# A change to a kernel

A Trainium2 kernel in raw Bass. Each change is traced through the code before it is run; then its result is given, and at the end why.

## The inputs

From the reference program:

~~~python
D_MODEL = 1024
BATCH = 1
SEQ = 512
DEPTH = 2
CTX_LEN = 256
GRID_W = 64
HEAD_DIM = 64
N_HEADS_A = (D_MODEL // 2) // HEAD_DIM
N_KV_A = N_HEADS_A // 4
GQA_GROUP = N_HEADS_A // N_KV_A
WINDOW = 128
BLOCK = 128
BAND = BLOCK + 2 * WINDOW
CONV_CH = D_MODEL // 4
CONV_W = 3
DIFF_DIM = 32
N_HEADS_C = (D_MODEL // 4) // (2 * DIFF_DIM)
N_EXPERTS = 16
EXPERT_FF = D_MODEL
CAPACITY_FACTOR = 2
ROPE_THETA = 10000.0
EPS = 1e-6
NEG_INF = -1e30
A_Q = N_HEADS_A * HEAD_DIM
A_KV = N_KV_A * HEAD_DIM
C_QK = N_HEADS_C * 2 * DIFF_DIM
C_V = N_HEADS_C * 2 * DIFF_DIM
PROJ_SPLITS = (A_Q, A_KV, A_KV, CONV_CH, CONV_CH, CONV_CH, C_QK, C_QK, C_V)
PROJ_DIM = A_Q + 2 * A_KV + 3 * CONV_CH + 2 * C_QK + C_V
MIX_DIM = A_Q + CONV_CH + C_V
kernel_name = 'hybrid_parallel_heads_ec_moe_dit'
_drawn_inputs = setup_inputs
def setup_inputs(seed: int = 0) -> dict:
    key = jax.random.key(seed)
    ks = jax.random.split(key, 20)
    D = D_MODEL
    f32 = jnp.float32
    def nrm(k, shape, s):
        return jax.random.normal(k, shape, f32) * s
    return {
        'x': nrm(ks[0], (BATCH, SEQ, D), 1.0),
        'c': nrm(ks[1], (BATCH, D), 1.0),
        'ctx': nrm(ks[2], (BATCH, CTX_LEN, D), 1.0),
        'c_ctx': nrm(ks[3], (D,), 1.0),
        'w_ada': nrm(ks[4], (DEPTH, D, 6 * D), 0.5 * D ** -0.5),
        'b_ada': nrm(ks[5], (DEPTH, 6 * D), 0.02),
        'norm1': 1.0 + nrm(ks[6], (DEPTH, D), 0.02),
        'norm2': 1.0 + nrm(ks[7], (DEPTH, D), 0.02),
        'w_in': nrm(ks[8], (DEPTH, D, PROJ_DIM), D ** -0.5),
        'w_out': nrm(ks[9], (DEPTH, MIX_DIM, D), MIX_DIM ** -0.5),
        'attn_sink': nrm(ks[10], (DEPTH, N_HEADS_A), 0.5),
        'conv_w': nrm(ks[11], (DEPTH, CONV_W, CONV_CH), CONV_W ** -0.5),
        'diff_lambda': nrm(ks[12], (DEPTH, 4, DIFF_DIM), 0.1),
        'diff_subln': 1.0 + nrm(ks[13], (DEPTH, 2 * DIFF_DIM), 0.02),
        'router': nrm(ks[14], (DEPTH, D, N_EXPERTS), D ** -0.5),
        'w_gate': nrm(ks[15], (DEPTH, N_EXPERTS, D, EXPERT_FF), D ** -0.5),
        'w_up': nrm(ks[16], (DEPTH, N_EXPERTS, D, EXPERT_FF), D ** -0.5),
        'w_down': nrm(ks[17], (DEPTH, N_EXPERTS, EXPERT_FF, D), EXPERT_FF ** -0.5),
        'norm_final': 1.0 + nrm(ks[18], (D,), 0.02),
    }
def setup_inputs(seed=0):
    import zlib
    import numpy as np
    out = dict(_drawn_inputs(seed))
    spreads = {}
    factors = {'norm1': 5.367,
     'norm2': 6.235,
     'attn_sink': 8.0,
     'diff_subln': 190.915,
     'norm_final': 23.819,
     'diff_lambda': 2.739}
    for name, (base, spread) in spreads.items():
        noise = np.random.default_rng([zlib.crc32(name.encode()), seed]).standard_normal(out[name].shape)
        drawn = base * np.exp(spread * noise) if base else spread * noise
        out[name] = __import__('jax').numpy.asarray(drawn.astype(out[name].dtype))
    for name, factor in factors.items():
        out[name] = (out[name] * factor).astype(out[name].dtype)
    return out
~~~

## The kernel

This version passes the check below. Parts that the changes do not touch are left out, as marked.

~~~python
import math
from contextlib import ExitStack
import numpy as np
import concourse.bass as bass
from concourse import mybir
F32 = mybir.dt.float32
F32R = mybir.dt.float32r
BF16 = mybir.dt.bfloat16
U32 = mybir.dt.uint32
ALU = mybir.AluOpType
ACT = mybir.ActivationFunctionType
AX_X = mybir.AxisListType.X
# ... lines 13 to 22 left out
CAPACITY_FACTOR = 2
# ... lines 24 to 52 left out
def build_program(nc, x, ctx, w_ada, w_adat, w_ahead, c_rows, w_in, w_out, router, w_gate, w_up, w_down, norm_final, small_in, rope, numbers, out):
    DEPTH, D = w_adat.shape[0], x.shape[2]
# ... lines 55 to 57 left out
    SEQ, CTX = x.shape[1], ctx.shape[1]
    NX, NC = SEQ // P, CTX // P
    NB = NX + NC
    T = NB * P
    KD = D // P
    NE = router.shape[3]
    F = w_gate.shape[5]
    KF = F // P
    CAPX, CAPC = CAPACITY_FACTOR * SEQ // NE, CAPACITY_FACTOR * CTX // NE
    CAP = CAPX + CAPC
# ... lines 68 to 73 left out
    assert (CAPX, CAPC) == (64, 32)
# ... lines 75 to 78 left out
    def sem(name):
        return es.enter_context(nc.semaphore(name))
    res = nc.dram_tensor("residual", (T, D), F32, kind="Internal").ap()
    xnd = nc.dram_tensor("normed_rows", (T, D), F32, kind="Internal").ap()
# ... lines 83 to 86 left out
    BIG = 7680
    def area(off, *dims):
        n = int(np.prod(dims))
        ap = arena[:, off:off + n]
        if len(dims) == 2:
            ap = ap.rearrange("p (a b) -> p a b", a=dims[0])
        return ap
# ... lines 94 to 96 left out
    qT = area(BIG, 4, T)
    kTd = area(BIG + 3072, 2, T)
    v_sb = area(BIG + 4608, NB, P)
    qd = [area(BIG + 5376, 2, T), ring[:, 9, 0:2 * T].rearrange("p (c m) -> p c m", c=2)]
    vd_sb = area(BIG + 6912, NB, 256)
    kd = area(BIG + 8448, 4, T // 2)
    KEY_HALVES = [(0, 1, 4), (2, 3, 5)]
    NPROB = 6
    prob = [area(BIG + 9984 + 769 * n, 769) for n in range(NPROB)]
    PT = [area(BIG + 14598, 6, P), area(BIG + 15366, 6, P)]
    PT += [ring[:, 11, 768 * n:768 * n + 768].rearrange("p (a m) -> p a m", a=6) for n in range(2)]
    dout = ring[:, 10, 0:2 * T].rearrange("p (c m) -> p c m", c=2)
    WK = BIG + 14592
# ... lines 110 to 115 left out
    PADX, PADC = SEQ + 2, CTX + 2
    upad = area(BIG + 16134, 2, PADX + PADC)
    n_x = [area(BIG + at, D) for at in (7424, 8448, 10240)]
    n_n = [area(BIG + 11264 + D * n, D) for n in range(2)]
    n_j = area(BIG + 5376, D)
    AHEAD = 2
    ahead = area(BIG + 9472, AHEAD * P)
    ahead_no = area(BIG + 9728, AHEAD * P)
    o_x = [area(BIG + D * n, D) for n in range(3)]
    o_n = [area(BIG + 3072 + D * n, D) for n in range(2)]
    o_h = [area(BIG + 5120 + D * n, 8, P) for n in range(2)]
    g1row = [area(BIG + 7168, D), area(BIG + 8192, D)]
    o_t = area(BIG + 9216, D)
    held = [area(8192 + D * t, D) for t in range(NX)]
    h_n = [area(BIG + 9216 - D * n, D) for n in range(2)]
    MOE1 = BIG + 5120
    onehot = area(BIG + 4608, NX * P)
    spare = [area(MOE1 + 1536, D), area(MOE1, D)]
    xg = [area(BIG + 10240, D), area(MOE1 + 1536, D)]
    sg = [area(BIG + 12032, F), area(MOE1 + 2560, 512)]
    hrow = [area(BIG + 13056, F), area(MOE1 + 3072, 512)]
    yg = [area(BIG + 14080, D), area(MOE1 + 3584, 512)]
    work = [area(BIG + 16384, 2 * P), area(MOE1 + 4096, 2 * P)]
    g2row = [area(BIG + 16640, D), area(MOE1 + 4352, 512)]
    fgain = area(BIG + 16384, D)
# ... lines 141 to 147 stand in the diff
    LATE = [SLOT * n for n in range(6)]
    EXTRA = [LATE, [BIG + 10240, BIG + 12288, BIG + 14336] + LATE[0:4]]
    EARLY = [0, 3]
    assert DEPTH == 2
# ... lines 152 to 158 left out
    eps = sb("eps", [P, 1])
# ... lines 160 to 174 left out
    stat = sb("stat", [P, 3, NB])
    smx = sb("smx", [P, 3, 8])
    rout = sb("rout", [P, DEPTH, KD, 2 * NE])
    aff = sb("aff", [P, NB, NE])
    affm = sb("affm", [P, 2, NB])
    afft = sb("afft", [P, 2, 96])
    vals = sb("vals", [LISTS, CAPX])
    idx = sb("idx", [LISTS, CAPX], U32)
    vpad = sb("vpad", [LISTS, P])
    ipad = sb("ipad", [LISTS, P])
    high = sb("high", [P, 2 * NE])
# ... lines 186 to 196 left out
    rootx = sb("rootx", [P, 1])
    perch = sb("perch", [1, 5, 2])
    psum = es.enter_context(nc.psum_tensor("psum", [P, 4096], F32))
    def bank(b, n=512, off=0):
        return psum[:, b * 512 + off:b * 512 + off + n]
# ... lines 202 to 214 left out
    AHEAD_UNITS = w_ahead.shape[1]
    assert 4 * HEAD_GROUPS == 2 * AHEAD_UNITS == 4 * NX
# ... lines 217 to 226 left out
            plan(("winC", l, tile), win_all[6 + tile:7 + tile])
        plan(("wout", l), wout_units(l))
        turn = RING + len(EXTRA[l])
        plan(("exp", l), [None for m in range(UNITS_E * NE) if m % turn < RING])
# ... lines 231 to 236 stand in the diff
    s_crow = sem("c_rows_loaded")
    s_crs = sem("c_rows_silu")
    s_crd = sem("silu_row_stored")
    s_mod = sem("mod_complete")
# ... lines 241 to 244 left out
    def long_place(l, m):
# ... lines 246 to 250 left out
        at = EXTRA[l][x]
        if l == 0:
            return arena[:, at:at + SLOT], extra_landed[EARLY[1] + x], 16 * (turn + 1)
        loads = len(range(RING + x - EARLY[1], UNITS_E * NE, TURN[0])) if x >= EARLY[1] else 0
        return arena[:, at:at + SLOT], extra_landed[x], 16 * (turn + 1 + loads)
# ... lines 256 to 267 left out
        before = sum(len(range(u % LONG_SLOTS, LONG_UNITS, LONG_SLOTS)) for j in range(l))
# ... lines 269 to 286 left out
    dch = sem("dve_chain")
# ... lines 288 to 304 left out
    def dlink(e, ins):
        chains["d"] += 1
        ins.then_inc(dch, 1)
        e.wait_ge(dch, chains["d"])
# ... lines 309 to 316 left out
    def nq(l):
        return NB if l < DEPTH - 1 else NX
# ... lines 319 to 377 left out
        return sum(ends(ks) for _, _, ks in conv_plan(l)[:max(i, 0)])
    def reader_before(l, i):
        mine = set(ATT[l][i].pt)
        return max([st.pair + 1 for st in ATT[l][:i] if mine & set(st.pt)], default=0)
# ... lines 382 to 388 stand in the diff
        s |= dict.fromkeys("pa pb".split(), NB - 1)
        s |= dict.fromkeys("rope ropeb".split(), NX)
        s |= dict.fromkeys("qe qde x1 ort orc oxn ot od oa lp lc lg".split(), n)
# ... lines 392 to 398 left out
        s |= dict.fromkeys("asub aexp aff aT pad rows ri".split(), len(list_groups(l)))
# ... lines 400 to 402 left out
        both = l < DEPTH - 1
# ... lines 404 to 410 left out
        s |= {f"stn{j}": 16 * len(range(j, n, 2)) for j in range(2)}
# ... lines 412 to 473 left out
    def _(sp):
        def load(n):
            if n >= RING:
                sp.wait_ge(free, spent(n) - RING + 1)
            src, k = units[n]
            sp.dma_start(slot(n, k), src).then_inc(landed[n % RING], 16)
        def load_long_ada(l, u):
            if u >= LONG_SLOTS:
                sp.wait_ge(*long_summed(l, u - LONG_SLOTS + 1))
            sp.dma_start(long_slot(l, u % LONG_SLOTS), w_adat[l, u]).then_inc(long_landed[u % LONG_SLOTS], 16)
        n = 0
        sp.dma_start(small[:], small_in[:, 0:SMALL]).then_inc(s_cload, 16)
        for l in range(DEPTH):
            base = where[("exp", l)]
            while n < base:
                if l and n == where[("winA", l)] + 3:
                    sp.wait_ge(*LS[l - 1]("sc", 16 * NE))
                    sp.wait_ge(*LS[l - 1]("sk", 16 * NE))
                    for j in range(AHEAD, 3):
                        sp.dma_start(n_x[j], res[toks(j), :]).then_inc(lead_in[j], 16)
                    for j in range(AHEAD, 3):
                        sp.wait_ge(*rows_landed(l, j))
                if n == where[("winD", l)]:
                    sp.wait_ge(free, spent(where[("winC", l, 0)] + LONG_SLOTS) - RING + 1)
                    if l == 0:
                        sp.dma_start(long_slot(l, LONG_SLOTS),
                                     c_rows.rearrange("(a s) k -> a s k", a=1).broadcast_to([P, 2, D])).then_inc(s_crow, 16)
                    else:
                        sp.wait_ge(s_crd, 16)
                        sp.dma_start(c_row(l, 0), silu_row[0:1, :].broadcast_to([P, D])).then_inc(s_crow, 16)
                    for u in range(2):
                        load_long_ada(l, u)
                if n == where[("winC", l, 0)]:
                    for u in range(2, LONG_UNITS):
                        load_long_ada(l, u)
                    sp.wait_ge(*long_summed(l, LONG_UNITS))
                    if l == 0:
                        sp.wait_ge(s_crd, 16)
                if l == DEPTH - 1 and n == where[("wout", l)] + 3:
                    sp.wait_ge(*LS[l]("S", 8 * nq(l)))
# ... lines 514 to 516 left out
            sp.wait_ge(*LS[l]("AV", 6 * nq(l)))
            sp.wait_ge(*LS[l]("dnorm", 2 * nq(l)))
            def load_long(which, expert, m0):
                for q in range(4):
                    m = m0 + q
                    dst, sem_of, _ = long_place(l, m)
                    if m < RING:
                        sp.wait_ge(free, spent(base) + m + 1 - RING)
                    elif m >= TURN[l]:
                        sp.wait_ge(free, spent(base) + m + 1 - TURN[l])
# ... lines 527 to 532 stand in the diff
                            for j in range(2):
                                sp.wait_ge(*LS[l](f"stn{j}", 16 * len(range(j, nq(l), 2))))
                    sp.dma_start(dst.rearrange("p (k n) -> p k n", k=2), wv[which][expert, q]).then_inc(sem_of, 16)
            m = 0
# ... lines 537 to 543 left out
        for t in range(NX):
            sp.wait_ge(f_out, t + 1)
            sp.dma_start(out[0, toks(t), :], held[t]).then_inc(s_end, 16)
        sp.wait_ge(s_end, 16 * NX)
    @block.gpsimd
    def _(pool):
# ... lines 550 to 553 left out
        pool.memset(eps[:], EPS)
# ... lines 555 to 575 left out
        for l in range(DEPTH):
# ... lines 577 to 594 left out
            def load_ahead(u):
                if u >= AHEAD_SLOTS:
                    pool.wait_ge(ahead_sum, 4 * (u - AHEAD_SLOTS + 1))
                pool.dma_start(ahead_w[u % AHEAD_SLOTS], w_ahead[0, u]).then_inc(ahead_landed[u % AHEAD_SLOTS], 16)
            for st in ATT[l]:
                if st.kind == "D":
# ... lines 601 to 603 left out
                    pool.tensor_scalar(p0, p0, smx[:, 2, u % 8:u % 8 + 1], None, ALU.mult).then_inc(L["first"], 1)
            tq = nq(l) * P
            pool.wait_ge(*L("mix", 2 * nq(l)))
            pool.tensor_tensor(sqd[:, :, 0:tq], dout[:, :, 0:tq], dout[:, :, 0:tq], ALU.mult).then_inc(L["dsq"], 1)
# ... lines 608 to 613 left out
            else:
                pool.wait_ge(s_crd, 16)
                pool.dma_start(ahead_c, silu_row.rearrange("(a s) k -> a s k", a=1).broadcast_to([P, 2, D])
                               ).then_inc(s_ahead_c, 16)
                for u in range(AHEAD_SLOTS):
                    load_ahead(u)
            for t in range(nq(l)):
                if l < DEPTH - 1:
# ... lines 622 to 639 stand in the diff
                pool.dma_start(fgain, norm_final.rearrange("(a n) -> a n", a=1).broadcast_to([P, D])
                               ).then_inc(s_nf, 16)
                pool.wait_ge(*L("lg", nq(l)))
                pool.dma_start(modrow[:], numbers.broadcast_to([P, SEQ])).then_inc(s_num, 16)
            pool.wait_ge(*L("ri", 1))
            plink(pool, pool.tensor_copy(gidx[0:CAPX, :], iT[0:CAPX, 0:1]))
            halves_of = res.rearrange("t (h n) -> (t h) n", h=2)
            quarters_of = res.rearrange("t (j n) -> (t j) n", j=4)
            def gather():
                pool.indirect_dma_start(out=xg[l][0:n_tok, :], out_offset=None, in_=xnd,
# ... lines 650 to 658 stand in the diff
                                        ).then_inc(L["gat"], 16)
                pool.wait_ge(*L("gl", 16))
            else:
                gather()
# ... lines 663 to 675 left out
            pool.sem_inc(L["yf"], 1)
            def idle(n):
                return pool.tensor_tensor(perch[:, n, :], perch[:, 4, :], perch[:, 4, :], ALU.add)
            def add_latent():
                pool.indirect_dma_start(out=halves_of,
                                        out_offset=bass.IndirectOffsetOnAxis(ap=sidx[:, 0:1], axis=0),
                                        in_=yg[l][:, 0:512], in_offset=None, compute_op=ALU.add
                                        ).then_inc(L["sc"], 16)
            def add_context():
                pool.indirect_dma_start(out=quarters_of,
                                        out_offset=bass.IndirectOffsetOnAxis(ap=sidx[:, 1:2], axis=0),
# ... lines 687 to 726 left out
    def _(act):
# ... lines 728 to 734 left out
        act.activation(lam2[:], lam2[:], ACT.Exp).then_inc(s_lam, 1)
        act.wait_ge(s_const, 1)
        for l in range(DEPTH):
            L = LS[l]
            def squared(t):
# ... lines 740 to 742 left out
                alink(act, act.activation(n_j, n_x[t % 3], ACT.Square, accum_out=stat[:, 0, t:t + 1]))
                act.activation(stat[:, 1, t:t + 1], stat[:, 0, t:t + 1], ACT.Sqrt, bias=eps[:], scale=1.0 / D
# ... lines 745 to 784 left out
            for i in range(NB + 1):
                if i < NB:
# ... lines 787 to 793 left out
                    act_last = act.activation(stat[:, 0, t:t + 1], eps[:], ACT.Copy)
# ... lines 795 to 806 left out
            def exponent(st, x):
# ... lines 808 to 814 left out
                act.activation(p, scored(st, x), ACT.Exp,
                               bias=smx[:, 0, u % 8:u % 8 + 1], accum_out=smx[:, 1, u % 8:u % 8 + 1]
                               ).then_inc(L["exp"], 1)
            for i in range(len(steps) + 2):
                j, part, ks = conv_piece(l, i - 1)
                if ends(ks) and j < 2:
                    act.wait_ge(*conv_done(l, j, part))
                    at, n = (1, SEQ) if part == "main" else (PADX + 1, CTX)
                    act.activation(upad[:, j, at:at + n], bank(6, n), ACT.Copy).then_inc(L["ce"], 1)
# ... lines 824 to 826 left out
                if i >= 2:
# ... lines 828 to 831 left out
                    for x, buf in enumerate(st.pt):
                        at, n = turned_at(st, x), len(st.blocks)
                        ins = act.activation(PT[buf][:, 0:n, :],
                                             psum[:, at:at + n * P].rearrange("p (a m) -> p a m", a=n), ACT.Copy)
                    ins.then_inc(L["c4"], 1)
# ... lines 837 to 845 stand in the diff
                    act.wait_ge(*L(f"stn{t % 2}", 16 * (t // 2)))
                alink(act, act.activation(row_n(l, t), row_x(l, t), ACT.Square, accum_out=stat[:, 0, t:t + 1]))
                act.activation(stat[:, 1, t:t + 1], stat[:, 0, t:t + 1], ACT.Sqrt, bias=eps[:], scale=1.0 / D
# ... lines 849 to 857 stand in the diff
                for k in range(4, 8):
                    ins = act.activation(o_h[t % 2][:, k, :], bank(5, P, (k - 4) * P), ACT.Identity,
                                         bias=mod[:, l, 24 + k, s:s + 1], scale=acol[:, l, 1, k, s:s + 1])
                ins.then_inc(L["oa"], 1)
# ... lines 862 to 866 left out
            act.wait_ge(*L("asub", len(list_groups(l))))
            act.activation(aff[:, b0:b1, :], aff[:, b0:b1, :], ACT.Exp).then_inc(L["aexp"], 1)
            act.wait_ge(*L("gx", 2 if l == DEPTH - 1 else 3))
            n_col = 512 if l == DEPTH - 1 else 768
            if l == DEPTH - 1:
# ... lines 872 to 877 stand in the diff
            for e, _ in body_experts(act):
                silu(e, unit_no(l, e, UP) if isinstance(e, int) and e == 0
                     else unit_no(l, e, GATE + 4 - UNITS_E))
            silu(NE - 1, unit_no(l, NE - 1, GATE + 4 - UNITS_E))
            act.activation(rootx[:], eps[:], ACT.Sqrt)
        for t in range(NX):
            act.wait_ge(f_sum, t + 1)
            alink(act, act.activation(spare[t % 2], held[t], ACT.Square, accum_out=stat[:, 0, t:t + 1]))
            act.activation(stat[:, 1, t:t + 1], stat[:, 0, t:t + 1], ACT.Sqrt, bias=eps[:], scale=1.0 / D
                           ).then_inc(f_rms, 1)
    @block.tensor
    def _(pe):
# ... lines 890 to 892 left out
        def ada_mm(gi, at=0):
# ... lines 894 to 896 left out
            for h in range(2):
                n = where[("ada", l, g)] + h
                arrive(pe, n)
                for j in range(4):
                    ins = mm(psum[32 * j:32 * j + 32, at:at + 512], cs[:, 4 * h + j, :], slot(n, 4)[:, j, :], start=h == 0,
# ... lines 902 to 920 left out
        for l in range(DEPTH):
# ... lines 922 to 1058 left out
            def turn(st):
# ... lines 1060 to 1064 left out
                for x in range(len(st.pt)):
                    at = turned_at(st, x)
# ... lines 1067 to 1118 left out
            def second_gates():
                pe.wait_ge(*L("x1", nq(l) - 1))
                for k in range(KD):
                    r0, c0 = 64 * (k // 4), (k % 4) * P
                    ins = mm(psum[r0:r0 + CAPX, c0:c0 + P], mod[:, l, 40 + k, 0:1].broadcast_to([P, CAPX]),
                             ident[:], start=True, stop=True)
                if not last:
                    for k in range(KD):
                        r0, c0 = 32 * (k // 2), 512 + (k % 2) * P
                        ins = mm(psum[r0:r0 + CAPC, c0:c0 + P], mod[:, l, 40 + k, 1:2].broadcast_to([P, CAPC]),
# ... lines 1129 to 1134 left out
            def mixed_rows(t, ks):
                for k in ks:
                    if t == 0 and k % 2 == 0:
                        arrive(pe, wo + k // 2)
                    for n in range(2):
                        ins = mm(bank(2 * (t % 2) + n), mixc(k)[:, toks(t)], slot(wo + k // 2, 2)[:, k % 2, n * 512:(n + 1) * 512],
                                 start=k == 0, stop=k == KD - 1)
                    if t == nq(l) - 1 and k % 2 == 1:
                        ins.then_inc(free, 1)
                if t < nq(l) - 1 and ks[-1] == KD - 1:
                    ins.then_inc(L["po"], 1)
# ... lines 1146 to 1166 left out
            def logits(t):
                pe.wait_ge(*L("lc", t + 1))
                if t == NX:
                    pe.wait_ge(*L("asub", 1))
                mm(bank(6, NE, t * NE), lgpart[t % 2], sel[:], start=True, stop=True).then_inc(L["lg"], 1)
            def turn_lists(g):
                rows = list_groups(l)[g][2][-1] + NE
                pe.wait_ge(*L("aff", g + 1))
                for b in range(2):
                    ins = tr(psum[0:rows, LISTS_AT + b * P:LISTS_AT + (b + 1) * P], afft[:, b, 0:rows], ident[:])
                ins.then_inc(L["aT"], 1)
# ... lines 1178 to 1184 stand in the diff
            for i in range(nq(l) + 1):
# ... lines 1186 to 1198 stand in the diff
                    logit_parts(i - 1)
                if i < nq(l):
                    mixed_rows(i, range(6, 8))
                if i >= 1:
                    logits(i - 1)
            if last:
# ... lines 1205 to 1211 stand in the diff
            def turn_rows(e):
                pe.wait_ge(*L("gat", e * 16 + 16))
                rows, step = (CAPX, CAPX) if last else (CAP, P)
                for k in range(KD):
                    ins = tr(bank(0, rows, k * step), xg[l][0:rows, k * P:(k + 1) * P], ident[0:rows, 0:rows])
                ins.then_inc(L["xt"], 1)
            def product(e, m0, b, lhs, lhs_c, between=None):
                for q in range(4):
# ... lines 1220 to 1223 left out
                    for kk in range(2):
# ... lines 1225 to 1230 left out
                        else:
                            for n in range(2):
                                for g in range(2):
                                    r0 = 64 * n + 32 * g
                                    ins = mm(psum[r0:r0 + 32, b * 512:(b + 1) * 512], lhs(k)[:, 32 * g:32 * g + 32],
# ... lines 1236 to 1245 left out
            def latent_in(par):
                return lambda k: xs[l][par][:, k, 0:CAPX]
            def context_in(par):
                return lambda k: xs[l][par][:, k, CAPX:CAP]
# ... lines 1250 to 1253 left out
            def part_of(e, m0, b, lhs, latents, before=None):
                for q in range(4):
# ... lines 1256 to 1259 left out
                    for kk in range(2):
                        k = 2 * q + kk
                        w = weights[:, kk * D:(kk + 1) * D]
                        for j in range(4):
                            r0, n, g = 32 * j, j // 2, j % 2
                            if latents:
                                ins = mm(psum[r0:r0 + 32, b * 512:(b + 1) * 512], lhs(k)[:, 32 * g:32 * g + 32],
                                         w[:, n * 512:(n + 1) * 512], start=k == 0, stop=k == KD - 1)
                            else:
                                ins = mm(psum[r0:r0 + 32, (b + 1) * 512:(b + 1) * 512 + 256], lhs(k),
# ... lines 1270 to 1273 left out
            def turn_context():
                pe.wait_ge(*L("gat", 16))
                for k in range(KD):
                    ins = tr(bank(0, CAPC, k * P + CAPX), xg[l][CAPX:CAP, k * P:(k + 1) * P], ident[CAPX:CAP, CAPX:CAP])
# ... lines 1278 to 1283 left out
            else:
                pe.wait_ge(*L("gl", 16))
                for k in range(KD):
                    ins = tr(bank(0, CAPX, k * P), xg[l][0:CAPX, k * P:(k + 1) * P], ident[0:CAPX, 0:CAPX])
# ... lines 1288 to 1290 left out
                part_of(0, GATE0, 2, latent_in(0), True, lambda q: slots_across(1) if q == 3 else None)
# ... lines 1292 to 1344 left out
    def _(dve):
        tt, ts, stt = dve.tensor_tensor, dve.tensor_scalar, dve.scalar_tensor_tensor
# ... lines 1347 to 1350 left out
        for j in range(4):
            dve.memset(spread[32 * j:32 * j + 32, 3:4], float(4 * SEQ + j))
        dlink(dve, dve.memset(halves[:], 0.0))
# ... lines 1354 to 1356 left out
        for l in range(DEPTH):
            ts(sublc[:, l:l + 1], pack[:, 60 + l:61 + l], 1.0 - lam_init(l), None, ALU.mult)
        dve.wait_ge(s_lamr, 16)
        lv = lamr.rearrange("p (a two d) -> p a two d", two=2, d=DIFF)
        dlink(dve, tt(lamp[:].rearrange("p l j d -> p (l j) d"), lv[:, :, 0, :], lv[:, :, 1, :], ALU.mult))
# ... lines 1362 to 1364 left out
        for l in range(DEPTH):
            stt(nlam[:, l:l + 1], lam2[:, l, 1:2], lam_init(l), lam2[:, l, 0:1], ALU.subtract, ALU.subtract)
# ... lines 1367 to 1372 left out
        def ada_col(gi, b=1):
# ... lines 1374 to 1376 left out
            dlink(dve, dve.tensor_reduce(modsum[:], parts[:, :, 0:2, :], axis=AX_X, op=ALU.add))
# ... lines 1378 to 1382 left out
        def norm_scales(l, which, n):
            c0, n0 = (8, 32)[which], 16 + 16 * which + 8 * l
            stt(acol[:, l, which, :, 0:n], mod[:, l, c0:c0 + 8, 0:n], 1.0,
                pack[:, n0:n0 + 8].unsqueeze(2).broadcast_to([P, 8, n]), ALU.add, ALU.mult).then_inc(s_norm[which], 1)
        def long_sums(l, first, count):
            n = long_streams(l)
            for o in range(first, first + count):
# ... lines 1390 to 1398 left out
                stt(products[:, o % 3, :], long_slot(l, u % LONG_SLOTS)[:, j, :], 1.0, c_row(l, s), ALU.mult, ALU.mult,
# ... lines 1400 to 1406 left out
        def ahead_sums(u):
            if u == 0:
                dve.wait_ge(s_ahead_c, 16)
            dve.wait_ge(ahead_landed[u % AHEAD_SLOTS], 16 * (u // AHEAD_SLOTS + 1))
            for o in range(4 * u, 4 * u + 4):
# ... lines 1412 to 1418 stand in the diff
                m = mod[:, 1, 0:2 * AHEAD_UNITS, :]
                tt(m, m, bcol[:, 1, 0:2 * AHEAD_UNITS].unsqueeze(2).broadcast_to([P, 2 * AHEAD_UNITS, 2]), ALU.add
                   ).then_inc(s_ahead_mod, 1)
                dve.wait_ge(s_ahead_mod, 1)
                norm_scales(1, 0, 2)
        def normed(l, t):
            L = LS[l]
            dve.wait_ge(*L("rt", t + 1))
            dlink(dve, dve.reciprocal(stat[:, 2, t:t + 1], stat[:, 1, t:t + 1]))
            if t >= 2:
                dve.wait_ge(*L("nt", t - 1))
            ts(n_n[t % 2], n_x[t % 3], stat[:, 2, t:t + 1], None, ALU.mult).then_inc(L["xn"], 1)
# ... lines 1431 to 1436 left out
        def swap_sin(src, n, dim, tab, tmp):
# ... lines 1438 to 1442 left out
            for w in range(2):
                tt(t4[:, :, :, w, :], s4[:, :, :, 1 - w, :],
                   S4[:, :, w, :].unsqueeze(1).broadcast_to([P, n, 2, h]), ALU.mult)
            return tab[:, 0:dim]
        for l in range(DEPTH):
# ... lines 1448 to 1451 left out
            for i in range(NB + 2):
                if i < NB:
                    t, s = i, stream(i)
                    dve.wait_ge(*L("nt", t + 1))
                    for k in range(4):
                        ins = ts(hT[:, k, toks(t)], bank(0, P, k * P), acol[:, l, 0, k, s:s + 1], mod[:, l, k, s:s + 1],
                                 ALU.mult, ALU.add)
# ... lines 1459 to 1462 left out
                if 1 <= i <= NB and i - 1 < NX:
# ... lines 1464 to 1471 left out
                    dlink(dve, tt(rq[t % 2].rearrange("p (h d) -> p h d", d=HEAD),
                                  bank(2 + t % 2).rearrange("p (h d) -> p h d", d=HEAD),
                                  C.unsqueeze(1).broadcast_to([P, HW, HEAD]), ALU.mult))
                    dlink(dve, tt(rq[t % 2], rq[t % 2], rtmp, ALU.add))
# ... lines 1476 to 1479 left out
                    dlink(dve, tt(k_out, k_in, C.unsqueeze(1).broadcast_to([P, NKV, HEAD]), ALU.mult))
# ... lines 1481 to 1490 left out
            for i in range(NB + 1):
                long_sums(l, sum(LONG_A[l]) + sum(LONG_D[l][:i]), LONG_D[l][i])
                if i < NX:
# ... lines 1494 to 1501 left out
                    dlink(dve, tt(rq[t % 2].rearrange("p (g d) -> p g d", d=DIFF),
# ... lines 1503 to 1505 left out
                if i >= 1:
                    t = i - 1
                    dve.wait_ge(*L("tb", t + 1))
                    h, at = key_place(t)
# ... lines 1510 to 1524 left out
            def mixed(st):
# ... lines 1526 to 1530 left out
                if gain_chunk(l, st):
                    t, cc = gain_chunk(l, st)
                    stt(hT[:, 6 + cc, toks(t)], dout[:, cc, toks(t)], sublc[:, l:l + 1], psum[:, a0 + P:a0 + 2 * P],
                        ALU.mult, ALU.mult).then_inc(L["dnorm"], 1)
                dve.tensor_copy((dout[:, st.n // 2, :] if st.kind == "D" else mixc(st.n))[:, toks(st.b)],
                                psum[:, a0:a0 + P]).then_inc(L["mix"], 1)
# ... lines 1537 to 1558 left out
            for i in range(len(steps) + 4):
# ... lines 1560 to 1564 left out
                if i >= 6 and sums_here(l, steps[i - 6]):
                    dve.wait_ge(*L("drt", 1))
                    dve.reciprocal(dms[:, 2, 0:nq(l)], dms[:, 1, 0:nq(l)]).then_inc(L["dsr"], 1)
                if 1 <= i <= len(steps):
# ... lines 1569 to 1572 left out
                    dve.reciprocal(smx[:, 2, u:u + 2], smx[:, 1, u:u + 2]).then_inc(L["rc"], 1)
                    dve.wait_ge(*L("rc", st.i + 1))
                    if st.kind == "D":
                        r = smx[:, 2, u + 1:u + 2]
                        tt(r, r, nlam[:, l:l + 1], ALU.mult).then_inc(L["rl"], 1)
                    else:
                        ts(p0, p0, smx[:, 2, u:u + 1], None, ALU.mult)
                        ts(p1, p1, smx[:, 2, u + 1:u + 2], None, ALU.mult).then_inc(L["scaled"], 1)
# ... lines 1581 to 1583 left out
                if 1 <= i <= len(steps) and steps[i - 1].kind == "D":
# ... lines 1585 to 1589 left out
                    stt(p0, p1, smx[:, 2, u + 1:u + 2], p0, ALU.mult, ALU.add).then_inc(L["scaled"], 1)
# ... lines 1591 to 1599 left out
            def shifted(g):
                b0, b1 = list_groups(l)[g][0:2]
                lgt = bank(6, (b1 - b0) * NE, b0 * NE).rearrange("p (b e) -> p b e", e=NE)
                dve.wait_ge(*L("lg", b1))
                dlink(dve, dve.tensor_reduce(affm[:, 0, b0:b1], lgt, axis=AX_X, op=ALU.max))
                tt(aff[:, b0:b1, :], lgt, per_block(0, b0, b1), ALU.subtract).then_inc(L["asub"], 1)
            def affinities(g):
                b0, b1 = list_groups(l)[g][0:2]
                dve.wait_ge(*L("aexp", g + 1))
                dlink(dve, dve.tensor_reduce(affm[:, 0, b0:b1], aff[:, b0:b1, :], axis=AX_X, op=ALU.add))
                dlink(dve, dve.reciprocal(affm[:, 1, b0:b1], affm[:, 0, b0:b1]))
                for b in range(b0, b1, 2):
                    ins = tt(afft[:, :, 16 * b:16 * b + NE], aff[:, b:b + 2, :],
                             affm[:, 1, b:b + 2].unsqueeze(2).broadcast_to([P, 2, NE]), ALU.mult)
                ins.then_inc(L["aff"], 1)
# ... lines 1615 to 1617 left out
            def lists_in(g):
                rows = list_rows(g)
                dve.wait_ge(*L("aT", g + 1))
                if last:
                    dve.wait_ge(*L("stn0", 16 * len(range(0, nq(l), 2))))
                ins = dve.tensor_copy(work[l][rows, 0:2 * P], psum[rows, LISTS_AT:LISTS_AT + 2 * P])
                if g == 0:
                    ins.then_inc(L["li"], 1)
                    dve.wait_ge(*L("li", 1))
                else:
                    dlink(dve, ins)
            def best_eight(g, r):
                rows = list_rows(g)
                wk = work[l][rows, 0:2 * P]
                v8, i8 = vals[rows, 8 * r:8 * r + 8], idx[rows, 8 * r:8 * r + 8]
                dlink(dve, dve.max(v8, wk))
                dlink(dve, dve.max_index(i8, v8, wk))
                if 8 * r + 8 < list_groups(l)[g][3]:
                    dlink(dve, dve.match_replace(wk, v8, wk, -1.0))
            def copies(ap, n):
                return ap.unsqueeze(1).broadcast_to([NE, P // n, n])
            def slots_out(g):
                for pad, lists in ((vpad, vals), (ipad, idx)):
                    if g == 0:
                        dve.tensor_copy(pad[0:NE, :].rearrange("p (h c) -> p h c", h=2), copies(lists[0:NE, :], CAPX))
                        ins = ts(pad[32:48, :].rearrange("p (h c) -> p h c", h=2), copies(lists[32:48, ::-1], CAPX),
                                 float(2 * P) if pad is ipad else 0.0, None, ALU.add)
                    else:
# ... lines 1646 to 1656 stand in the diff
                dlink(dve, tt(token[:], high[:, NE:2 * NE], apart[:], ALU.add))
                dve.tensor_copy(iT[0:CAPX, :], token[0:CAPX, :]).then_inc(L["ri"], 1)
                tt(gT[:, 0, :], low_v, high[:, 0:NE], ALU.max)
                ts(jT[:, 0, :], token[:], spread[:, 0:1], spread[:, 1:2], ALU.mult, ALU.add)
                dve.wait_ge(*L("ri", 1))
            def context_placed():
                dve.wait_ge(*L("rows", 2))
                ts(cidx[:], ctx_i[0:CAPC, 0:1], float(SEQ), None, ALU.add)
                ts(iT[CAPX:CAP, :], ctx_i[CAPX:CAP, :], float(SEQ), None, ALU.add).then_inc(L["ri"], 1)
                dve.tensor_copy(gT[:, 1, :], ctx_v)
                ts(jT[:, 1, :], ctx_i, spread[:, 2:3], spread[:, 3:4], ALU.mult, ALU.add)
# ... lines 1668 to 1670 left out
            for t in range(nq(l)):
                s = stream(t)
                dve.wait_ge(*done_o(l, t))
                dve.wait_ge(*L(f"ox{t % 3}", 16 * (t // 3 + 1)))
# ... lines 1675 to 1695 stand in the diff
                for k in range(4):
                    ins = ts(o_h[t % 2][:, k, :], bank(4, P, k * P), acol[:, l, 1, k, s:s + 1],
# ... lines 1698 to 1718 stand in the diff
                dve.tensor_copy(gT[:, 1, :], token[:])
            parts = [(0, 0, CAPX)] if last else [(0, 0, CAPX), (1, CAPX, CAP)]
            turned = psum[:, 0:512 if last else 1024].rearrange("p (k m) -> p k m", k=8)
            def rows_in(e, par):
                dve.wait_ge(*L("xt", e + 1))
                for s, a, b in parts:
                    ins = tt(xs[l][par][:, :, a:b], turned[:, :, a:b],
                             acol[:, l, 1, :, s:s + 1].broadcast_to([P, 8, b - a]), ALU.mult)
# ... lines 1727 to 1732 left out
            def gated(e, units_done):
# ... lines 1734 to 1737 left out
                tt(hrow[l][:, 0:n_col], psum[:, 2048:2048 + n_col], sg[l][:, 0:n_col], ALU.mult).then_inc(L["he"], 1)
# ... lines 1739 to 1742 left out
            def rows_out(e, units_done):
# ... lines 1744 to 1750 left out
                if last:
                    if isinstance(e, int) and e == 0:
                        dve.wait_ge(s_num, 16)
                    ts(onehot, modrow[:], gcur[:, 1:2], gcur[:, 0:1], ALU.is_equal, ALU.mult)
# ... lines 1755 to 1757 left out
                if last:
                    tt(yg[l][:, 0:512], bank(6), g2row[l][:, 0:512], ALU.mult).then_inc(L["yg"], 1)
                    return
                stt(yg[l][:, 0:512], bank(6), gcur[:, 0:1], g2row[l][:, 0:512], ALU.mult, ALU.mult)
                stt(yg[l][:, 512:768], bank(7, 256), gcur[:, 1:2], g2row[l][:, 512:768], ALU.mult, ALU.mult
# ... lines 1763 to 1770 left out
            def first_latents():
                c0 = xs[l][0][:, :, 0:CAPX]
                dve.wait_ge(*L("xtl", 1))
                dlink(dve, tt(c0, turned[:, :, 0:CAPX], acol[:, l, 1, :, 0:1].broadcast_to([P, 8, CAPX]), ALU.mult))
                tt(c0, c0, mod[:, l, 24:32, 0:1].broadcast_to([P, 8, CAPX]), ALU.add).then_inc(L["xsl"], 1)
            def first_context():
                c1 = xs[l][0][:, :, CAPX:CAP]
                dve.wait_ge(*L("xt", 1))
                tt(c1, turned[:, :, CAPX:CAP], acol[:, l, 1, :, 1:2].broadcast_to([P, 8, CAPC]), ALU.mult
# ... lines 1780 to 1784 left out
            else:
                shifted(1)
                affinities(1)
                lists_in(1)
                best_eight(1, 0)
                best_eight(1, 1)
                first_latents()
                best_eight(1, 2)
                best_eight(1, 3)
# ... lines 1794 to 1799 stand in the diff
                    rows_out(e - 1, unit_no(l, e, DOWN + 4 - UNITS_E))
                rows_in(e + 1, 1 - par)
                if last and not first_one:
                    summed(e - 1, 0)
# ... lines 1804 to 1825 left out
            stt(yg[l][:, 0:512], bank(6), gcur[:, 0:1], g2row[l][:, 0:512], ALU.mult, ALU.mult).then_inc(last_yg, 1)
# ... lines 1827 to 1831 left out
            stt(yg[l][:, 512:768], bank(7, 256), gcur[:, 1:2], g2row[l][:, 512:768], ALU.mult, ALU.mult
# ... lines 1833 to 1844 left out
        for t in range(NX):
# ... lines 1846 to 1848 left out
            dlink(dve, dve.reciprocal(stat[:, 2, t:t + 1], stat[:, 1, t:t + 1]))
            dve.wait_ge(f_sum, t + 1)
            stt(held[t], held[t], stat[:, 2, t:t + 1], fgain, ALU.mult, ALU.mult).then_inc(f_out, 1)
# ... lines 1852 to 1884 left out
~~~

## The check

Each version is built for the chip and then run in the instruction-level simulator with its race detector on. The run must end, and the outputs must be finite and agree with the reference within bounds. A version can fail by a data race, a semaphore race, a deadlock, NaN or inf, wrong values, a read of memory that it has not written, or a refusal by the build. The simulator fills memory that was never written with NaN and refuses most reads of bytes that still belong to an earlier tile. The race detector takes semaphore waits and drains, with what follows from them, as order. Queue order serves between TensorE's matmuls and transposes, except in the row-tile case below; on another engine it does not order a compute instruction's write after an earlier compute instruction's read, whatever the distance. It also counts as data races, when nothing orders them, two engines on one PSUM bank and 32-partition quadrant, reads included; two matmuls from different row tiles of one tiling mode into one bank and quadrant; and two Pool instructions in which different Q7 cores both read or both write the same 16 partitions, the cores being counted from each operand's start partition. A wait on an engine's compute instruction covers its earlier compute instructions. Most reads of SBUF or PSUM bytes last written under another tensor's name are refused, padding included.

## Change 1, to the kernel above

~~~diff
--- before.py
+++ after.py
@@ -141,7 +141,7 @@
     AHEAD_SLOTS = 2
     ahead_w = [area(BIG + 10240 + SLOT * n, 2, D) for n in range(AHEAD_SLOTS)]
     ahead_c = area(BIG + 14336, 2, D)
-    ahead_p = area(BIG + 16640, D).bitcast(BF16).rearrange("p (a k) -> p a k", a=2)
+    ahead_p = [area(at, D).bitcast(BF16).rearrange("p (a k) -> p a k", a=2) for at in (BIG + 16640, BIG + 7424)]
     sqd = area(BIG + 8448, 2, T)
     xs = [[area(BIG + 5120 + 8 * CAP * n, 8, CAP) for n in range(2)], [area(MOE1 + 8 * CAPX * n, 8, CAPX) for n in range(2)]]
     hTs = [area(BIG + 5120 + 16 * CAP, 6, P), area(MOE1 + 16 * CAPX, 4, P)]
@@ -231,6 +231,7 @@
     ahead_sum = sem("ahead_sum")
     ahead_landed = [sem(f"ahead_landed{s}") for s in range(AHEAD_SLOTS)]
     s_ahead_c = sem("ahead_c_rows")
+    s_first_gather = sem("first_gather_issued")
     s_ahead_mod = sem("ahead_mod_complete")
     long_sum = sem("long_sum")
     long_landed = [sem(f"long_landed{s}") for s in range(LONG_SLOTS)]
@@ -382,7 +383,7 @@
     def list_groups(l):
         latents = (0, NX, (0, 32), CAPX)
         return [latents, (NX, NB, (64,), CAPC)] if l < DEPTH - 1 else [latents]
-    LISTS_AT, MERGED_AT = 3840, 256
+    LISTS_AT = 3840
     def signals(l):
         n = nq(l)
         s = dict.fromkeys("xn rt nt hd ha kvc ta ke vdc tb kde".split(), NB)
@@ -527,6 +528,7 @@
                     if m == RING + EARLY[l]:
                         sp.wait_ge(free, spent(where[("wout", l)]) + 4)
                         if l < DEPTH - 1:
+                            sp.wait_ge(s_first_gather, 1)
                             sp.wait_ge(*LS[l]("ot", nq(l)))
                             for j in range(3):
                                 sp.wait_ge(*LS[l](f"stx{j}", 16 * len(range(j, nq(l), 3))))
@@ -622,18 +624,18 @@
                     pool.wait_ge(*L("x1", t + 1))
                     pool.dma_start(res[toks(t), :], o_x[t % 3]).then_inc(L[f"stx{t % 3}"], 16)
                     if 1 <= t < NX:
-                        load_ahead(2 * t + 1)
+                        load_ahead(2 * t)
                 pool.wait_ge(*L("oxn", t + 1))
                 pool.dma_start(xnd[toks(t), :], row_n(l, t)).then_inc(L[f"stn{t % 2}"], 16)
-                if l < DEPTH - 1 and t < NX - 1:
-                    load_ahead(2 * t + 2)
+                if l < DEPTH - 1 and 1 <= t < NX:
+                    load_ahead(2 * t + 1)
                 if l < DEPTH - 1 and t + 3 < nq(l):
                     pool.wait_ge(*L(f"stx{t % 3}", 16 * (t // 3 + 1)))
                     pool.dma_start(o_x[t % 3], rows(t + 3)).then_inc(L[f"ox{t % 3}"], 16)
             for j in range(3 if l < DEPTH - 1 else 0):
                 pool.wait_ge(*L(f"stx{j}", 16 * len(range(j, nq(l), 3))))
             for j in range(2):
-                pool.wait_ge(*L(f"stn{j}", 16 * len(range(j, nq(l), 2))))
+                pool.wait_ge(*L(f"stn{j}", 16 * len(range(j, NX, 2))))
             n_tok = CAP if l < DEPTH - 1 else CAPX
             if l == DEPTH - 1:
                 pool.wait_ge(*L("x1", nq(l)))
@@ -650,9 +652,12 @@
                                         in_offset=bass.IndirectOffsetOnAxis(ap=gidx[0:n_tok, 0:1], axis=0)
                                         ).then_inc(L["gat"], 16)
             if l < DEPTH - 1:
-                pool.indirect_dma_start(out=xg[l][0:CAPX, :], out_offset=None, in_=xnd,
+                pool.indirect_dma_start(out=xg[l][0:CAPX, :], out_offset=None, in_=xnd[0:SEQ, :],
                                         in_offset=bass.IndirectOffsetOnAxis(ap=gidx[0:CAPX, 0:1], axis=0)
                                         ).then_inc(L["gl"], 16)
+                pool.sem_inc(s_first_gather, 1)
+                for j in range(2):
+                    pool.wait_ge(*L(f"stn{j}", 16 * len(range(j, nq(l), 2))))
                 pool.wait_ge(*L("ri", 2))
                 pool.indirect_dma_start(out=xg[l][CAPX:CAP, :], out_offset=None, in_=xnd,
                                         in_offset=bass.IndirectOffsetOnAxis(ap=cidx[:, 0:1], axis=0)
@@ -837,9 +842,14 @@
                     if i >= 4 and sums_here(l, steps[i - 4]):
                         act.wait_ge(*L("dss", 1))
                         act.activation(dms[:, 1, 0:nq(l)], dms[:, 0, 0:nq(l)], ACT.Sqrt, bias=eps[:]).then_inc(L["drt"], 1)
+            act.activation(rootx[:], eps[:], ACT.Sqrt)
             act.wait_ge(s_norm[1], l + 1)
             for t in range(nq(l)):
                 s = stream(t)
+                if t == NX:
+                    act.wait_ge(*L("asub", 1))
+                    act.activation(aff[:, 0:NX, :], aff[:, 0:NX, :], ACT.Exp).then_inc(L["aexp"], 1)
+                    act.activation(rootx[:], eps[:], ACT.Sqrt)
                 act.wait_ge(*L("x1", t + 1))
                 if t >= 2:
                     act.wait_ge(*L("ot", t - 1))
@@ -849,9 +859,8 @@
                                ).then_inc(L["ort"], 1)
                 act.wait_ge(*L("orc", t + 1))
                 act.activation(row_n(l, t), row_x(l, t), ACT.Copy, scale=stat[:, 2, t:t + 1]).then_inc(L["oxn"], 1)
-                if t == NX:
-                    act.wait_ge(*L("asub", 1))
-                    act.activation(aff[:, 0:NX, :], aff[:, 0:NX, :], ACT.Exp).then_inc(L["aexp"], 1)
+                if t == nq(l) - 1:
+                    act.activation(rootx[:], eps[:], ACT.Exp)
                 act.wait_ge(*L("ot", t + 1))
                 if t >= 2:
                     act.wait_ge(*L("lg", t - 1))
@@ -872,6 +881,8 @@
                 act.wait_ge(*L("stn0", 16 * len(range(0, nq(l), 2))))
             act.activation(g2row[l][:, 0:n_col], psum[:, 0:n_col], ACT.Copy).then_inc(L["g2e"], 1)
             n_col = 512 if l == DEPTH - 1 else 768
+            if l < DEPTH - 1:
+                act.wait_ge(ahead_sum, 4 * AHEAD_UNITS)
             def silu(e, units_done):
                 act.wait_ge(free, units_done)
                 act.activation(sg[l][:, 0:n_col], psum[:, 1024:1024 + n_col], ACT.Silu).then_inc(L["silu"], 1)
@@ -1178,7 +1189,7 @@
             def slots_across(g):
                 pe.wait_ge(*L("pad", g + 1))
                 for r0 in list_groups(l)[g][2]:
-                    b, off = (5, 0) if r0 == 64 else (7 - r0 // 32, MERGED_AT)
+                    b, off = (5, 0) if r0 == 64 else (3 - r0 // 32, 0)
                     mm(bank(b, NE, off), vpad[r0:r0 + NE, :], sel[r0:r0 + NE, :], start=True, stop=True)
                     ins = mm(bank(b, NE, off + NE), ipad[r0:r0 + NE, :], sel[r0:r0 + NE, :], start=True, stop=True)
                 ins.then_inc(L["rows"], 1)
@@ -1186,13 +1197,18 @@
                 if i < nq(l):
                     if i >= 2:
                         pe.wait_ge(*L("x1", i - 1))
-                    mixed_rows(i, range(0, 4))
+                    if i == NX + 1:
+                        mixed_rows(i, range(0, 3))
+                        turn_lists(0)
+                        mixed_rows(i, range(3, 4))
+                    else:
+                        mixed_rows(i, range(0, 4))
                 else:
                     second_gates()
                 if i >= 1:
                     turned_rows(i - 1)
-                if i == NX + 1:
-                    turn_lists(0)
+                if i == NX + 2:
+                    slots_across(0)
                 if i < nq(l):
                     mixed_rows(i, range(4, 6))
                 if i >= 1:
@@ -1205,7 +1221,6 @@
                 turn_lists(0)
                 slots_across(0)
             else:
-                slots_across(0)
                 turn_lists(1)
             pe.wait_ge(*L("ri", 1))
             pe.wait_ge(*L("g2e", 1))
@@ -1412,7 +1427,7 @@
                 c, s = divmod(o, 2)
                 if o >= 2:
                     dve.wait_ge(ahead_sum, o - 1)
-                stt(ahead_p[:, o % 2, :], ahead_w[u % AHEAD_SLOTS][:, c % 2, :], 1.0, ahead_c[:, s, :], ALU.mult, ALU.mult,
+                stt(ahead_p[u == AHEAD_UNITS - 1][:, o % 2, :], ahead_w[u % AHEAD_SLOTS][:, c % 2, :], 1.0, ahead_c[:, s, :], ALU.mult, ALU.mult,
                     accum_out=mod[:, 1, c, s:s + 1]).then_inc(ahead_sum, 1)
             if u == AHEAD_UNITS - 1:
                 dve.wait_ge(ahead_sum, 4 * AHEAD_UNITS)
@@ -1646,11 +1661,11 @@
                         ins = dve.tensor_copy(pad[64:80, :].rearrange("p (h c) -> p h c", h=4),
                                               copies(lists[64:80, 0:CAPC], CAPC))
                 ins.then_inc(L["pad"], 1)
-            low_v, low_i = [bank(7, NE, MERGED_AT + n * NE) for n in (0, 1)]
+            low_v, low_i = [bank(3, NE, n * NE) for n in (0, 1)]
             ctx_v, ctx_i = [bank(5, NE, n * NE) for n in (0, 1)]
             def latents_merged():
                 dve.wait_ge(*L("rows", 1))
-                dlink(dve, dve.tensor_copy(high[:], bank(6, 2 * NE, MERGED_AT)))
+                dlink(dve, dve.tensor_copy(high[:], bank(2, 2 * NE)))
                 tt(first[:], low_v, high[:, 0:NE], ALU.is_ge)
                 dlink(dve, tt(apart[:], low_i, high[:, NE:2 * NE], ALU.subtract))
                 dlink(dve, tt(apart[:], apart[:], first[:], ALU.mult))
@@ -1675,21 +1690,26 @@
                 if last and t >= 2:
                     dve.wait_ge(*L("ot", t - 1))
                     dve.wait_ge(*L(f"stn{t % 2}", 16 * (t // 2)))
+                if t == NX:
+                    shifted(0)
                 part = row_n(l, t) if last else o_t
                 dlink(dve, tt(part, bank(2 * (t % 2), D), g1row[s], ALU.mult))
                 tt(row_x(l, t), row_x(l, t), part, ALU.add).then_inc(L["x1"], 1)
                 if t == NX:
-                    shifted(0)
-                if t == NX + 1:
-                    best_eight(0, 4)
-                dve.wait_ge(*L("ort", t + 1))
-                dve.reciprocal(stat[:, 2, t:t + 1], stat[:, 1, t:t + 1]).then_inc(L["orc"], 1)
-                if not last and t < NX:
-                    ahead_sums(2 * t)
-                if t == NX:
                     affinities(0)
                 if t == NX + 1:
                     best_eight(0, 5)
+                dve.wait_ge(*L("ort", t + 1))
+                dve.reciprocal(stat[:, 2, t:t + 1], stat[:, 1, t:t + 1]).then_inc(L["orc"], 1)
+                if not last and 1 <= t < NX:
+                    ahead_sums(2 * t - 1)
+                if t == NX:
+                    lists_in(0)
+                    best_eight(0, 0)
+                if t == NX + 1:
+                    best_eight(0, 6)
+                    best_eight(0, 7)
+                    slots_out(0)
                 dve.wait_ge(*L("ot", t + 1))
                 if t >= 2:
                     dve.wait_ge(*L("lg", t - 1))
@@ -1698,21 +1718,17 @@
                              mod[:, l, 24 + k, s:s + 1], ALU.mult, ALU.add)
                 ins.then_inc(L["od"], 1)
                 if not last and t < NX:
-                    ahead_sums(2 * t + 1)
+                    ahead_sums(2 * t)
                 if t == NX:
-                    lists_in(0)
-                    for r in range(4):
+                    for r in range(1, 5):
                         best_eight(0, r)
-                if t == NX + 1:
-                    best_eight(0, 6)
-                    best_eight(0, 7)
             if last:
                 shifted(0)
                 affinities(0)
                 lists_in(0)
                 for r in range(CAPX // 8):
                     best_eight(0, r)
-            slots_out(0)
+                slots_out(0)
             latents_merged()
             n_set = 2
             if last:
@@ -1794,6 +1810,7 @@
                 slots_out(1)
                 context_placed()
                 first_context()
+                ahead_sums(AHEAD_UNITS - 1)
             for e, par in body_experts(dve):
                 first_one = isinstance(e, int) and e == 0
                 if not first_one:
~~~

### Trace

**Step 1. The hunks in order.** NX=4, NC=2, nq(0)=6, nq(1)=4, AHEAD_UNITS=8, SLOT=2048.
- `ahead_p`: becomes two views, at BIG+16640 and BIG+7424.
- `s_first_gather`: new semaphore; Pool increments it, SP waits.
- `MERGED_AT`: removed; merged lists move from banks 6/7 to banks 2/3.
- Pool: `load_ahead` indices shift, the wait before the first gather drops to the NX tiles, that gather reads `xnd[0:SEQ, :]`, and full `stn` waits follow it.
- ACT: `rootx` table warm-ups; first Exp on `aff` moves before the `x1` wait at t=4; silu waits on `ahead_sum` 32.
- PE: `turn_lists(0)` goes inside tile 5's `mixed_rows`; `slots_across(0)` goes to i=6.
- DVE: `shifted`, `affinities`, `best_eight` and `slots_out` move; unit 7 of `ahead_sums` moves after `first_context`.

**Step 2. Ahead loads against sums.** Slots 0 and 1 start with units 0 and 1. Pool loads 2t, then 2t+1, for t=1..3; load u waits `ahead_sum` >= 4(u-1). DVE sums unit 0 at t=0, units 1, 2 at t=1, units 3, 4 at t=2, units 5, 6 at t=3, and unit 7 late.
- t=1: load 2 needs 4, met at t=0. Load 3 needs 8, met by `ahead_sums(1)`, which sits before DVE's `ot` wait.
- t=2: load 4 needs 12 (unit 2, end of t=1); load 5 needs 16 (unit 3, middle of t=2).
- t=3: load 6 needs 20 and load 7 needs 24 (unit 5, middle of t=3).

Each sum finds its load issued no later than the start of its own tile. All eight units are summed once, with no cycle.

**Step 3. Does anything overwrite unit 7's operands before the late sum?** Slot 1 is BIG+12288..14336 and `ahead_c` is BIG+14336..16384.
- `xg[0]` is BIG+10240..11264. It hits only slot 0, whose unit 6 is summed at t=3, before `ri`.
- `sg[0]` starts at BIG+12032 and takes 768 columns, so it reaches BIG+12800 inside slot 1. `act.wait_ge(ahead_sum, 4 * AHEAD_UNITS)` guards it.
- `hrow` and `yg` are written by DVE after `dve.wait_ge(ahead_sum, 4 * AHEAD_UNITS)`.
- Layer 0's extra slots end at 12288 = BIG+4608.

The operands survive.

**Step 4. The new scratch at BIG+7424..8448.** `hTs[0]` is BIG+6656..7424, so it ends exactly there. `g1row` does overlap, but its last read is inside `dlink(dve, tt(part, ..., g1row[s], ...))`, and the link makes DVE wait for it. `n_x[0]` shares these bytes for layer 1; part of its load code is left out, but those rows include expert results that DVE makes after this sum. Unit 7's `o` alternates halves under `ahead_sum` >= o-1. The old view at BIG+16640 gives way to `g2row[0]`: ACT writes that only after `asub` 2, which follows unit 6 on DVE. No unordered access appears.

**Step 5. Partial `stn` waits.** Pool waits `stn0`, `stn1` >= 32, while tiles 4 and 5 also raise them. Could tile 4's DMA fill part of tile 2's count? ACT's `act.wait_ge(*L(f"stn{t % 2}", 16 * (t // 2)))` under `t >= 2` requires 32 before tile 4's `row_n` write, and Pool's store waits on `oxn` 5. Stores 2 and 4 are never in flight together. The Trainium skill's DMA page warns of exactly such shared counts; here the chain excludes it. The early gather is limited to rows 0..511, stores 4 and 5 write rows 512 and up. The context gather follows the full 48.

**Step 6. SP behind `s_first_gather`.** SP stops at m=RING. The gather needs `ri` 1, hence `rows` 1, `pad` 1 and the tile loops; these use `wout` and ahead loads already issued, none of SP's later loads. Pool increments once. SP still waits the stores before reusing `o_x` and `o_n`.

**Step 7. Tile 4 order across engines.** DVE calls `shifted(0)` before `x1` 5, needing `lg` 4. PE issues that at i=4 after `lc` 4; its `x1` wait there is only 3. The copy raising `lc` is in left-out lines. Could it come in ACT's fifth iteration, behind the moved `asub` wait? The passing code already had that wait ahead of everything left out of that iteration, with `asub` needing `lg` 4, so `lc` 4 comes in an earlier iteration. ACT then runs Exp, `aexp` lets `affinities(0)` finish, and `aff` releases PE.

**Step 8. `turn_lists(0)` inside `mixed_rows(5)`.** Accumulation is in banks 2/3 and the transposes write bank 7, so no partial sum loses its bits. PE's `logits(3)` already waited on `lc` 4, so earlier tiles' logit copies are over. `lists_in(0)` reads bank 7 and waits `li` before the `od` of tile 4, so `logit_parts(4)`, which needs that `o_h`, follows the read. The split `range(0, 3)`, `range(3, 4)` keeps the `free` increments at k=1 and 3. DVE's `lists_in` waits `aT`, which needs only `aff`; no cycle forms.

**Step 9. Banks 2/3 for merging.** At i=6 these hold tile 5's rows. PE's own `x1` wait is only for 5, so is DVE still reading them? `slots_across(0)` waits `pad` 1, raised by `slots_out(0)` after tile 5's linked read. The row tiles at 0 and 32 go to different banks (3 and 2). DVE later reads `low_v` in bank 3 without a link, after `ri` 1; PE writes there next only from `xs`, whose signal comes from a later DVE instruction and covers the read. In layer 1, `turn_lists`/`slots_across` stay after the loop and use the same `pad` order. Expressions i=5, 6 never occur there, since i stops at 4.

**Step 10. Top-k and `rootx`.** Rounds run 0; 1..4; 5; 6, 7; then `slots_out(0)`: all 64 entries, once. The last layer keeps its full range and gains its own `slots_out`. DVE's t=5 work before `orc` waits on nothing from tile 5's transpose. The `rootx` writes are separated by `alink` waits or, between the new Exp and the Sqrt after the experts, by ACT's waits on PE, and nobody reads the value; `eps` is ready after `s_const`.

**Step 11. Late modulation.** `mod[:, 1, ...]`, its bias and `norm_scales(1, 0, 2)` complete before DVE enters the expert body; `s_norm` signals the scales. DVE's sum needs unit 7's landing and nothing from silu, so ACT's wait on 32 cannot loop.

**Step 12. Weighing.** No fault followed. The riskiest access is PE's merge into banks 2/3 at i=6, closed by `pe.wait_ge(*L("pad", g + 1))`; next is `sg` over slot 1, closed by the silu wait. Left-out bank choices and the semaphore total leave some doubt. The forecast is a pass.

Verdict before the run: it passes the check (chance of passing: 83 in 100).

### Result

The version passed the check. It also gave the right result on a Trainium2 chip.

## Why change 1 passed

A near version failed with a data race:

~~~text
PsumBankConflict: PSUM bank conflict (core 0): DVE READ(psum) and the earlier PE WRITE(psum) both use PSUM bank 7, partitions 0-31, and nothing orders them: the earlier instruction is PE instruction #1668 and engine DVE is only synchronized with PE instructions through #1667.
Prior Instruction I-4632 :  PE Matmult wait:S[od]>=6 out=[dt.float32@psum_set+3712:[[4096, 32], [1, 128]]] in=[dt.float32@arena_set+13824:[[25360, 128], [1, 128]], dt.float32@rout_set:[[512, 128], [1, 32]]] start_tensor_calc=True stop_tensor_calc=False tile_size=(128, 32) tile_position=(0, 0) 
[cut]
~~~

From that version to this one:

~~~diff
--- before.py
+++ after.py
@@ -384,5 +384,5 @@
         latents = (0, NX, (0, 32), CAPX)
         return [latents, (NX, NB, (64,), CAPC)] if l < DEPTH - 1 else [latents]
-    LISTS_AT, MERGED_AT = 3840, 256
+    LISTS_AT = 3840
     def signals(l):
         n = nq(l)
@@ -1190,5 +1190,5 @@
                 pe.wait_ge(*L("pad", g + 1))
                 for r0 in list_groups(l)[g][2]:
-                    b, off = (5, 0) if r0 == 64 else (7 - r0 // 32, MERGED_AT)
+                    b, off = (5, 0) if r0 == 64 else (3 - r0 // 32, 0)
                     mm(bank(b, NE, off), vpad[r0:r0 + NE, :], sel[r0:r0 + NE, :], start=True, stop=True)
                     ins = mm(bank(b, NE, off + NE), ipad[r0:r0 + NE, :], sel[r0:r0 + NE, :], start=True, stop=True)
@@ -1662,9 +1662,9 @@
                                               copies(lists[64:80, 0:CAPC], CAPC))
                 ins.then_inc(L["pad"], 1)
-            low_v, low_i = [bank(7, NE, MERGED_AT + n * NE) for n in (0, 1)]
+            low_v, low_i = [bank(3, NE, n * NE) for n in (0, 1)]
             ctx_v, ctx_i = [bank(5, NE, n * NE) for n in (0, 1)]
             def latents_merged():
                 dve.wait_ge(*L("rows", 1))
-                dlink(dve, dve.tensor_copy(high[:], bank(6, 2 * NE, MERGED_AT)))
+                dlink(dve, dve.tensor_copy(high[:], bank(2, 2 * NE)))
                 tt(first[:], low_v, high[:, 0:NE], ALU.is_ge)
                 dlink(dve, tt(apart[:], low_i, high[:, NE:2 * NE], ALU.subtract))
~~~

The riskiest place is the merge of the latent lists, because `slots_across(0)` now runs at `i == NX + 2`, ahead of `logit_parts(5)` and `logits(5)` in that trip. DVE's `latents_merged` waits only `rows` 1, which covers PE through the list matmuls and nothing after them.

The near version kept those lists in banks 7 and 6. The reported PE write lands at `psum_set+3712`, which is bank 7 column 128, waits `S[od]>=6` and reads `arena_set+13824`, which is `o_h[1]`: tile 5's logit part. It is #1668, while DVE is synchronized only through #1667. The DVE read is likely `low_v`; the message does not name it. Bank 6 had the same exposure to `logits(5)`; no run shows it.

Different columns do not help. The message, and the PSUM page's rule by bank and 32-partition quadrant, decide the case.

The passing version uses `(3 - r0 // 32, 0)`, `bank(3, NE, n * NE)` and `bank(2, 2 * NE)`. PE work after the merge in the loop uses bank 6 in the printed `logits` and, by the message, bank 7 in `logit_parts`, whose body is left out. In the printed code bank 2 is next written by `part_of(0, GATE0, 2, latent_in(0), True, ...)` from `xs`, made by DVE after the merge; that call does not write bank 3, and the next write to bank 3 is in left-out lines.

In the kernel before the change, `slots_across(0)` stood after the loop, so the logit writes preceded `rows`.

The trace in hindsight. Step 9 decided it: tile 5's reads of banks 2/3 end before `pad` 1, and the next PE writes there come from `xs`. It did not ask why banks 7 and 6 had been given up.

Step 2 is false in "Each sum finds its load issued no later than the start of its own tile": loads 2, 4 and 6 follow Pool's `x1` wait for tiles 1, 2 and 3, so they are issued after `x1` inside the tile that sums them. No cycle results, since those sums come at the end of the tile.

Step 7 argued around left-out lines for `lc`, and step 9 assumed a left-out wait before `part_of`. The pass settles both doubts for the simulator.

To carry over. When a PE step whose result another engine reads is moved earlier, list every later PE write to the same bank and 32-partition quadrant, since the reader's wait on the moved step does not cover them even at other columns.
